# A change to a kernel

A Trainium2 kernel in Tile. Each change is traced through the code before it is run; then its result is given, and at the end why.

## The inputs

From the reference program:

~~~python
D_MODEL = 1024
BATCH = 1
SEQ = 1024
DEPTH = 2
MLA_HEADS = 8
QK_NOPE_DIM = 128
QK_ROPE_DIM = 64
V_HEAD_DIM = 128
Q_LORA_RANK = 384
KV_LORA_RANK = 256
ROPE_THETA = 10000.0
Q_BLOCK = 128
FOURIER_GROUPS = 4
FOURIER_GROUP_DIM = 128
FOURIER_WIDTH = FOURIER_GROUPS * FOURIER_GROUP_DIM
EVEN_IN_WIDTH = Q_LORA_RANK + KV_LORA_RANK + QK_ROPE_DIM + FOURIER_WIDTH
EVEN_MIX_WIDTH = MLA_HEADS * V_HEAD_DIM + FOURIER_WIDTH
SGU_CHUNK = 128
SGU_GROUPS = 8
SGU_WIDTH = 2 * D_MODEL
SGU_GROUP_DIM = SGU_WIDTH // SGU_GROUPS
D_FF = ((8 * D_MODEL + 3 * 256 - 1) // (3 * 256)) * 256
N_EVEN = (DEPTH + 1) // 2
N_ODD = DEPTH // 2
DN_ALPHA = (2 * DEPTH) ** 0.25
DN_BETA = (8 * DEPTH) ** -0.25
LN_EPS = 1e-5
RMS_EPS = 1e-6
kernel_name = "hybrid_mla_fnet_sgu_deepnorm_encoder"
_drawn_inputs = setup_inputs
def setup_inputs(seed: int = 0) -> dict:
    key = jax.random.key(seed)
    ks = jax.random.split(key, 24)
    def nrm(k, shape, scale):
        return jax.random.normal(k, shape, jnp.float32) * scale
    def gain(k, shape):
        return 1.0 + 0.02 * jax.random.normal(k, shape, jnp.float32)
    def small(k, shape):
        return 0.02 * jax.random.normal(k, shape, jnp.float32)
    E, O, L = N_EVEN, N_ODD, DEPTH
    return {
        "x": jax.random.normal(ks[0], (BATCH, SEQ, D_MODEL), jnp.float32),
        "even_w_in": nrm(ks[1], (E, D_MODEL, EVEN_IN_WIDTH), D_MODEL ** -0.5),
        "even_q_norm": gain(ks[2], (E, Q_LORA_RANK)),
        "even_w_uq": nrm(ks[3], (E, Q_LORA_RANK, MLA_HEADS * (QK_NOPE_DIM + QK_ROPE_DIM)), Q_LORA_RANK ** -0.5),
        "even_kv_norm": gain(ks[4], (E, KV_LORA_RANK)),
        "even_w_uk": nrm(ks[5], (E, KV_LORA_RANK, MLA_HEADS * QK_NOPE_DIM), KV_LORA_RANK ** -0.5),
        "even_w_uv": nrm(ks[6], (E, KV_LORA_RANK, MLA_HEADS * V_HEAD_DIM), KV_LORA_RANK ** -0.5 * DN_BETA),
        "even_w_out": nrm(ks[7], (E, EVEN_MIX_WIDTH, D_MODEL), EVEN_MIX_WIDTH ** -0.5 * DN_BETA),
        "odd_w_in": nrm(ks[8], (O, D_MODEL, 2 * SGU_WIDTH), D_MODEL ** -0.5),
        "odd_sgu_norm_g": gain(ks[9], (O, SGU_WIDTH)),
        "odd_sgu_norm_b": small(ks[10], (O, SGU_WIDTH)),
        "odd_w_spatial": nrm(ks[11], (O, SGU_GROUPS, SGU_CHUNK, SGU_CHUNK), SGU_CHUNK ** -0.5),
        "odd_b_spatial": gain(ks[12], (O, SGU_GROUPS, SGU_CHUNK)),
        "odd_w_out": nrm(ks[13], (O, SGU_WIDTH, D_MODEL), SGU_WIDTH ** -0.5 * DN_BETA),
        "mix_ln_g": gain(ks[14], (L, D_MODEL)),
        "mix_ln_b": small(ks[15], (L, D_MODEL)),
        "ffn_w_gate": nrm(ks[16], (L, D_MODEL, D_FF), D_MODEL ** -0.5),
        "ffn_w_up": nrm(ks[17], (L, D_MODEL, D_FF), D_MODEL ** -0.5 * DN_BETA),
        "ffn_w_down": nrm(ks[18], (L, D_FF, D_MODEL), D_FF ** -0.5 * DN_BETA),
        "ffn_ln_g": gain(ks[19], (L, D_MODEL)),
        "ffn_ln_b": small(ks[20], (L, D_MODEL)),
    }
def setup_inputs(seed=0):
    import zlib
    import numpy as np
    out = dict(_drawn_inputs(seed))
    spreads = {}
    factors = {'even_q_norm': 8.0,
     'even_w_uq': 5.425,
     'even_kv_norm': 8.0,
     'even_w_uk': 5.743,
     'even_w_uv': 4.923,
     'odd_sgu_norm_g': 8.0,
     'odd_sgu_norm_b': 8.0,
     'odd_b_spatial': 8.0}
    for name, (base, spread) in spreads.items():
        noise = np.random.default_rng([zlib.crc32(name.encode()), seed]).standard_normal(out[name].shape)
        drawn = base * np.exp(spread * noise) if base else spread * noise
        out[name] = __import__('jax').numpy.asarray(drawn.astype(out[name].dtype))
    for name, factor in factors.items():
        out[name] = (out[name] * factor).astype(out[name].dtype)
    return out
~~~

## The kernel

This version passes the check below. Parts that the changes do not touch are left out, as marked.

~~~python
import math
from contextlib import ExitStack
import numpy as np
import concourse.bass as bass
import concourse.tile as tile
from concourse import mybir
from concourse.masks import make_identity
F32 = mybir.dt.float32
F32R = mybir.dt.float32r
AF = mybir.ActivationFunctionType
ALU = mybir.AluOpType
AX = mybir.AxisListType
P = 128
D = 1024
S = 1024
NT = S // P
HEADS = 8
QL = 384
KVL = 256
NOPE = 128
ROPE = 64
FG = 4
FD = 128
DFF = 2816
SGU = 2048
# ... lines 26 to 31 stand in the diff
    ang = np.arange(S, dtype=np.float32)[:, None] * inv.astype(np.float32)[None, :]
    c, s = np.cos(ang).T, np.sin(ang).T
    rope_c = np.concatenate([c, c, c, c], 0).astype(np.float32)
    rope_s = np.concatenate([-s, s, -s, s], 0).astype(np.float32)
    n = np.arange(FD, dtype=np.int64)
    a = 2.0 * np.pi * ((n[:, None] * n[None, :]) % FD) / FD
    norm = 1.0 / math.sqrt(float(S) * FD)
    chan = np.concatenate([np.cos(a) * norm, np.sin(a) * norm], 1).astype(np.float32)
# ... lines 40 to 45 stand in the diff
        "t_rope_c": np.ascontiguousarray(rope_c),
        "t_rope_s": np.ascontiguousarray(rope_s),
        "t_chan": np.ascontiguousarray(chan),
# ... lines 49 to 54 stand in the diff
        self.tc, self.nc, self.a, self.out = tc, tc.nc, aps, out
        self.dump, self.upto = dump or {}, upto
        self.uid = 0
    def name(self, s):
        self.uid += 1
        return f"{s}{self.uid}"
    def pool(self, name, side, bufs=1):
        return self.tc.tile_pool(name=self.name(name), bufs=bufs, side=side, reuse_waits="tile")
    def sub(self, out, a, b):
        self.nc.vector.tensor_tensor(out, a, b, op=ALU.subtract)
    def split(self, hi, lo, src):
        self.nc.scalar.copy(hi, src)
        self.sub(lo, src, hi.bitcast(F32))
    def mm3(self, ps, l, r, start, stop):
        (lh, ll), (rh, rl) = l, r
        mm = self.nc.tensor.matmul
        mm(ps, lh, rh, start=start, stop=False)
        mm(ps, lh, rl, start=False, stop=False)
        mm(ps, ll, rh, start=False, stop=stop)
    def mm_bank(self, shape=(P, 512)):
# ... lines 75 to 91 stand in the diff
        self.wx, self.wcount = None, 0
    def more_weights(self, es, side):
        self.wx, self.wcount = es.enter_context(self.pool("wtx", side)), 0
    def wpair(self):
        pool, bufs = self.wp, self.wbufs[1]
        if self.wx is not None:
            self.wcount += 1
# ... lines 99 to 112 stand in the diff
        for k in range(8):
            nc.tensor.transpose(ps[:, k, :], src[:, k * P:(k + 1) * P], self.ident)
        hi, lo = xT[t // 4]
        c = slice((t % 4) * P, (t % 4 + 1) * P)
        self.split(hi[:, :, c], lo[:, :, c], ps)
    def xT_tiles(self, pool):
        return [tuple(pool.tile([P, 8, 512], F32R, tag=f"x{h}{b}", name=self.name("xT")) for h in "hl") for b in range(2)]
    def projT(self, ps, u, xT, tb, off=0, kn=8, width=P):
        hi, lo = u
        xh, xl = xT[tb]
        for k in range(kn):
            c = slice(off, off + width)
            self.mm3(ps, (hi[:, k, c], lo[:, k, c]), (xh[:, k, :], xl[:, k, :]), k == 0, k == kn - 1)
    def dstep(self, pages, units, first, post=None, after=None):
        nc = self.nc
        n = len(pages)
        for t in range(NT):
            for c in range(2):
                ps = self.mm_bank()
                tc_, cc = slice(t * P, (t + 1) * P), slice(c * 512, (c + 1) * 512)
                for i, ((ph, pl), (wh, wl)) in enumerate(zip(pages, units)):
                    self.mm3(ps, (ph[:, tc_], pl[:, tc_]), (wh[:, cc], wl[:, cc]), i == 0, i == n - 1)
                if first:
                    nc.vector.scalar_tensor_tensor(self.acc[t][:, cc], self.acc[t][:, cc], ALPHA, ps, ALU.mult, ALU.add)
                else:
# ... lines 138 to 149 stand in the diff
        self.nc.sync.dma_start(bt, b.partition_broadcast(P))
        return gt, bt
    def rstd_of(self, out, var, eps, mul=None):
        nc = self.nc
        n = out.shape[1]
        if mul is None:
            nc.vector.tensor_scalar(out, var, eps, None, op0=ALU.add)
# ... lines 157 to 163 stand in the diff
        rs = self.small.tile([P, 1], F32, tag="rs", name=self.name("rs"))
        for c in range(2):
# ... lines 166 to 173 stand in the diff
            self.ps = top.enter_context(tc.tile_pool(name="psum", bufs=2, space=bass.MemoryType.PSUM))
            dr = top.enter_context(tc.tile_pool(name="dram", bufs=1, space=bass.MemoryType.DRAM))
            cp = top.enter_context(self.pool("const", "left"))
            self.small = top.enter_context(self.pool("small", "left", bufs=4))
            self.ident = cp.tile([P, P], F32, name="ident")
            make_identity(nc, self.ident)
# ... lines 180 to 183 left out
            mix = [dr.tile([P, S], F32, name=f"mix{i}") for i in range(12)]
            xs = [dr.tile([P, D], F32, name=f"xs{i}") for i in range(NT)]
            self.even_front(mix)
            if self.upto <= 1:
                return
# ... lines 189 to 199 stand in the diff
                self.open_weights(top, 3, 4)
                vt = self.pool("vt", "left")
                vp = vt.__enter__()
                tpages = self.odd_front(xT2, vp)
            with ExitStack() as e2:
                self.more_weights(e2, "right")
                self.mlp_pools(e2, "right")
                for t in range(NT):
                    nc.sync.dma_start(self.acc[t], xs[t])
# ... lines 209 to 215 stand in the diff
    def dump_tiles(self, name, tiles):
        if name in self.dump:
            for i, t in enumerate(tiles):
                self.nc.sync.dma_start(self.dump[name][i * P:(i + 1) * P, :], t)
    def mlp_pools(self, es, side):
        self.hp = es.enter_context(self.pool("h", side, bufs=4))
        ap = es.enter_context(self.pool("acc", side))
        self.acc = [ap.tile([P, D], F32, name=self.name("acc")) for _ in range(NT)]
        self.gbp = es.enter_context(self.pool("gb", side))
        self.tp = es.enter_context(self.pool("mt", side, bufs=2))
    def hpair(self):
# ... lines 227 to 236 stand in the diff
            pair = lambda n: (cn.tile([P, S], F32R, name=n + "h"), cn.tile([P, S], F32R, name=n + "l"))
            cq = [pair(f"cq{i}") for i in range(3)]
            ckv = [pair(f"ckv{i}") for i in range(2)]
            kr = pair("kr")
            gq = cn.tile([P, 3], F32, name="gq")
            gkv = cn.tile([P, 2], F32, name="gkv")
            with ExitStack() as fs:
                fp = fs.enter_context(self.pool("fefo", "left"))
                fe = [fp.tile([P, 512], F32, name=f"fe{i}") for i in range(FG)]
                fo = [fp.tile([P, 512], F32, name=f"fo{i}") for i in range(FG)]
                f512 = fp.tile([P, FG], F32, name="f512")
                chan = fp.tile([P, 2, P], F32, name="chan")
# ... lines 249 to 292 stand in the diff
                        self.projT(ps1, u, xT, 1)
                        nc.scalar.copy(up, ps1)
                        rev = up[:, 511:0:-1]
                        nc.vector.tensor_tensor(fe[g][:, 1:512], ps0[:, 1:512], rev, op=ALU.add)
                        nc.vector.tensor_tensor(fo[g][:, 1:512], ps0[:, 1:512], rev, op=ALU.subtract)
# ... lines 298 to 300 left out
                    kv = self.rms(kvr, gkv, ckv, rp)
                    next(kv)
                    fold(0)
                    next(kv)
                    fold(1)
# ... lines 306 to 312 stand in the diff
                            self.projT(ps, u, xT, tb)
                            nc.scalar.copy(qr[i][:, tb * 512:(tb + 1) * 512], ps)
                    qn = self.rms(qr, gq, cq, rp)
# ... lines 316 to 320 left out
                self.fourier(fe, fo, f512, chan, mix)
            self.attention(cq, ckv, kr, rc, rs, mix)
    def rotate(self, pool, ps, c, s):
        nc = self.nc
        t = pool.tile([P, 512], F32, tag="rt", name=self.name("rt"))
        w = pool.tile([P, 512], F32, tag="rw", name=self.name("rw"))
        nc.scalar.copy(t, ps)
        for b in range(4):
            nc.sync.dma_start(w[b * 32:(b + 1) * 32, :], t[(b ^ 1) * 32:((b ^ 1) + 1) * 32, :])
        nc.gpsimd.tensor_tensor(t, t, c, op=ALU.mult)
        nc.gpsimd.tensor_tensor(w, w, s, op=ALU.mult)
        nc.vector.tensor_tensor(t, t, w, op=ALU.add)
        return t
    def rms(self, craw, gain, dst, rp):
        nc, n = self.nc, len(craw)
        sqs = []
        for tb in range(2):
# ... lines 338 to 349 left out
        pss = []
        for tb in range(2):
# ... lines 352 to 362 left out
    def fourier(self, fe, fo, f512, chan, mix):
        nc, a = self.nc, self.a
        with ExitStack() as es:
# ... lines 366 to 380 left out
            for k, src in ((0, fe), (1, fo)):
                for gr in range(FG):
                    ps = self.mm_bank((P, 4, P))
                    for st in range(4):
                        nc.tensor.matmul(ps[:, st, :], src[gr][:, st * P:(st + 1) * P], chan[:, k, :], start=True, stop=True)
                    c = slice(gr * P, (gr + 1) * P)
                    self.split(g[k][0][:, :, c], g[k][1][:, :, c], ps)
            ps = self.mm_bank()
            for gr in range(FG):
                nc.tensor.matmul(ps[0:1, gr * P:(gr + 1) * P], f512[:, gr:gr + 1], chan[:, 0, :], start=True, stop=True)
            self.split(gst[0], gst[1], ps[0:1, :])
            py = self.mm_bank((P, FG, 2))
            y512 = gp.tile([P, FG], F32, name="y512")
            asb = [gp.tile([P, 512], F32, name=self.name("asb")) for _ in range(FG)]
            for k in range(2):
# ... lines 396 to 409 stand in the diff
                        nc.tensor.matmul(acc[gr], gst[0][:, c], alt, start=False, stop=False)
                        nc.tensor.matmul(acc[gr], gst[1][:, c], alt, start=False, stop=True)
                        nc.scalar.copy(asb[gr], acc[gr])
                    for gr in range(FG):
                        c = slice(gr * P, (gr + 1) * P)
                        for st in range(4):
                            nc.tensor.matmul(py[:, gr, :], g[0][0][:, st, c], altc, start=st == 0, stop=False)
                            nc.tensor.matmul(py[:, gr, :], g[0][1][:, st, c], altc, start=False, stop=False)
                        nc.tensor.matmul(py[:, gr, :], gst[0][:, c], one, start=False, stop=False)
                        nc.tensor.matmul(py[:, gr, :], gst[1][:, c], one, start=False, stop=True)
                    nc.vector.tensor_copy(y512, py[:, :, 0])
                else:
                    for gr in range(FG):
                        y = gp.tile([P, S], F32, tag="yT", name=self.name("yT"), bufs=2)
                        self.sub(y[:, 0:512], asb[gr], acc[gr])
                        nc.vector.tensor_tensor(y[:, 1023:512:-1], asb[gr][:, 1:512], acc[gr][:, 1:512], op=ALU.add)
                        nc.vector.tensor_copy(y[:, 512:513], y512[:, gr:gr + 1])
# ... lines 427 to 455 stand in the diff
                    self.mm3(ps, (u[0][:, k, c], u[1][:, k, c]), (src[k][0][:, s], src[k][1][:, s]), k == 0, k == n - 1)
            def rope(hp, tb):
                d = st[hp]
                if tb == 0:
                    d["qs"] = [T([P, S], F32R, "qs", 3) for h in range(2)]
                s = slice(tb * 512, (tb + 1) * 512)
                ps = self.mm_bank()
                up(ps, d["ur"], 3, slice(0, P), cq, tb)
                rr = self.rotate(ap, ps, rc[:, s], rs[:, s])
                lo = T([P, 512], F32R, "rl")
                for h in range(2):
                    p = slice(h * 64, (h + 1) * 64)
                    qs = d["qs"][h]
                    self.split(qs[p, s], lo[p, :], rr[p, :])
                    o = slice((1 - h) * 64, (2 - h) * 64)
                    nc.sync.dma_start(qs.bitcast(F32)[o, s], lo.bitcast(F32)[p, :])
            def qk(hp, h, which, tb):
                d = st[hp]
                if tb == 0:
                    d[which, h] = tuple(T([P, S], F32R, f"{which}{x}{h}") for x in "hl")
                s = slice(tb * 512, (tb + 1) * 512)
                c = slice(h * P, (h + 1) * P)
                ps = self.mm_bank()
                if which == "q":
                    up(ps, d["un"], 3, c, cq, tb)
# ... lines 481 to 497 left out
            def scores(hp, h, qt):
# ... lines 499 to 503 left out
                for kb in range(2):
                    for i, (l, r) in enumerate(passes):
                        nc.tensor.matmul(sc[:, kb, :], l[:, s], r[:, kb * 512:(kb + 1) * 512], start=i == 0, stop=i == 4)
                nm = self.small.tile([P, 1], F32, tag="nm", name=self.name("nm"))
                den = self.small.tile([P, 1], F32, tag="den", name=self.name("den"))
                nc.vector.tensor_reduce(nm, sc, axis=AX.XY, op=ALU.max, negate=True)
                p = T([P, S], F32, "p", 2)
                nc.scalar.activation(p, sc.rearrange("p a b -> p (a b)"), AF.Exp, bias=nm, accum_out=den)
                nc.vector.reciprocal(den, den)
                nc.vector.tensor_scalar(p, p, den, None, op0=ALU.mult)
                d["p", h, qt] = p
            def turn(hp, h, qt):
                d = st[hp]
                if qt % 2 == 0:
                    d["pt"] = [tuple(T([P, 4, 256], F32R, f"pt{x}", 3) for x in "hl") for half in range(2)]
                p, pt = d.pop(("p", h, qt)), d["pt"]
                for half in range(2):
                    ps = self.mm_bank((P, 4, P))
                    for k in range(4):
                        kt = half * 4 + k
                        nc.tensor.transpose(ps[:, k, :], p[:, kt * P:(kt + 1) * P], self.ident)
                    o = slice((qt % 2) * P, (qt % 2 + 1) * P)
                    self.split(pt[half][0][:, :, o], pt[half][1][:, :, o], ps)
                if qt % 2 == 1:
# ... lines 528 to 544 stand in the diff
                return [lambda tb=tb, w=w: qk(hp, 1, w, tb) for w in "qk" for tb in range(2)]
            items = [(hp, h, qt) for hp in range(HEADS // 2) for h in range(2) for qt in range(NT)]
            weights(0)
# ... lines 548 to 550 left out
            for i in range(len(items) + 3):
                if i < len(items):
                    hp, h, qt = items[i]
                    if qt == 0 and h == 0:
                        side += back(hp)
                    if qt == 0 and h == 1 and hp + 1 < HEADS // 2:
                        weights(hp + 1)
                        side += front(hp + 1)
                    scores(hp, h, qt)
                    left = max(1, NT - 1 - qt)
                    for _ in range(-(-len(side) // left)):
                        side.pop(0)()
                if 1 <= i <= len(items):
                    turn(*items[i - 1])
                if i >= 3 and (i - 3) % 2 == 1:
                    hp, h, qt = items[i - 3]
                    pv(hp, h, qt // 2)
        self.dump_dram("mix", mix)
    def dump_dram(self, name, tiles):
        if name in self.dump:
            for i, t in enumerate(tiles):
# ... lines 572 to 584 stand in the diff
        groups = [order[i:i + 2] for i in range(0, 8, 2)] + [order[8:]]
# ... lines 586 to 595 stand in the diff
        self.dump_tiles("x0", self.acc)
# ... lines 597 to 607 stand in the diff
                for j, (ug, uu) in zip(js, us):
                    ps = self.s_bank()
                    self.projT(ps[:, 0, :], ug, xT, tb)
                    self.projT(ps[:, 1, :], uu, xT, tb)
                    c = slice(tb * 512, (tb + 1) * 512)
                    sg = self.tp.tile([P, 512], F32, tag="sg", name=self.name("sg"))
                    nc.scalar.activation(sg, ps[:, 0, :], AF.Silu)
# ... lines 615 to 621 stand in the diff
        gate_up((0, 1))
        done = 2
        for gi, js in enumerate(groups):
            last = gi == len(groups) - 1
            want = min(nj, js[-1] + 2)
            while done < want:
                gate_up((done,))
                done += 1
# ... lines 630 to 652 stand in the diff
                    ps = self.mm_bank((P, 256))
                    xh, xl = xT[t // 4]
                    s = slice((t % 4) * P, (t % 4 + 1) * P)
                    for k in range(8):
                        wh, wl = units[k // 4]
                        self.mm3(ps, (xh[:, k, s], xl[:, k, s]), (wh[:, k % 4, :], wl[:, k % 4, :]), k == 0, k == 7)
                    nc.scalar.activation(vpage[:, t, :], ps, AF.Gelu)
                    nc.vector.bn_stats(st[:, t, g, :], vpage[:, t, :])
            mv = T([P, NT, 2], F32, "mv")
            rstd = T([P, NT], F32, "rstd")
            for t in range(NT):
                nc.vector.bn_aggr(mv[:, t, :], st[:, t].rearrange("p g s -> p (g s)"))
            self.rstd_of(rstd, mv[:, :, 1], LN_EPS)
            tpages = []
            for g in range(8):
# ... lines 668 to 675 stand in the diff
                tpage = V().rearrange("p (j s) -> p j s", j=2)
# ... lines 677 to 683 stand in the diff
                        ut = T([P, 512], F32, "ut", 2)
                        nc.scalar.activation(ut, ps, AF.Gelu)
                        ss = self.mm_bank((P, 4, P))
                        for n in range(4):
                            nc.tensor.matmul(ss[:, n, :], vs[g][:, tb * 4 + n, jj * P:(jj + 1) * P], wsT[:, g, :], start=True, stop=True)
                        sb = T([P, 4, P], F32, "sb", 2)
                        nc.vector.tensor_tensor(sb, ss, bs[:, g, :].unsqueeze(1).broadcast_to([P, 4, P]), op=ALU.add)
                        nc.gpsimd.tensor_tensor(tpage[:, jj, tb * 512:(tb + 1) * 512], sb.rearrange("p n c -> p (n c)"), ut, op=ALU.mult)
# ... lines 692 to 704 stand in the diff
            last = gi == len(groups) - 1
            if last:
                vt.__exit__(None, None, None)
# ... lines 708 to 728 stand in the diff
        trunk(tc, aps, out)
    r = run_bass_kernel_spmd(nc, [arrays], core_ids=[0])
    return r.results[0]["out"]
~~~

## The check

Each version is built for the chip and then run in the instruction-level simulator with its race detector on. The run must end, and the outputs must be finite and agree with the reference within bounds. A version can fail by a data race, a semaphore race, a deadlock, NaN or inf, wrong values, a read of memory that it has not written, or a refusal by the build. The simulator fills memory that was never written with NaN and refuses most reads of bytes that still belong to an earlier tile. Tile gives a tile its slot at its first write; tiles of one tag take their slots in the order in which the code first writes them, while other ready work may be reordered; a deadlock over slots is found when the kernel is built. The race detector takes semaphore waits and drains, with what follows from them, as order. Queue order serves between TensorE's matmuls and transposes, except in the row-tile case below; on another engine it does not order a compute instruction's write after an earlier compute instruction's read, whatever the distance. It also counts as data races, when nothing orders them, two engines on one PSUM bank and 32-partition quadrant, reads included; two matmuls from different row tiles of one tiling mode into one bank and quadrant; and two Pool instructions in which different Q7 cores both read or both write the same 16 partitions, the cores being counted from each operand's start partition. A wait on an engine's compute instruction covers its earlier compute instructions. Most reads of SBUF or PSUM bytes last written under another tensor's name are refused, padding included.

## Change 1, to the kernel above

~~~diff
--- before.py
+++ after.py
@@ -26,6 +26,8 @@
 ALPHA = 4.0 ** 0.25
 LN_EPS = 1e-5
 RMS_EPS = 1e-6
+QUICK = 6
+LAG = 3
 SCALE = (NOPE + ROPE) ** -0.5
 def tables():
     inv = np.float32(1.0) / (np.float32(10000.0) ** (np.arange(0, ROPE, 2, dtype=np.float32) / np.float32(ROPE)))
@@ -40,6 +42,7 @@
     m = np.arange(S // 2, dtype=np.int64)
     b = 2.0 * np.pi * ((m[:, None] * m[None, :]) % S) / S
     seq = np.concatenate([np.cos(b), np.sin(b)], 0).astype(np.float32)
+    seq = seq.reshape(4, 2, P, 512).transpose(0, 2, 1, 3)
     alt = np.where(np.arange(512) % 2 == 0, 1.0, -1.0).astype(np.float32)
     altc = np.repeat(alt[:P, None], 2, axis=1)
     return {
@@ -49,6 +52,46 @@
         "t_seq": np.ascontiguousarray(seq),
         "t_alt": np.ascontiguousarray(alt[None, :]),
         "t_altc": np.ascontiguousarray(altc),
+    }
+def layouts(i):
+    c = np.ascontiguousarray
+    f = {n: np.asarray(v) for n, v in i.items()}
+    x = f["x"][0]
+    def cols(w, width=P, kn=8):
+        k, n = w.shape
+        w = w.reshape(k // (kn * P), kn, P, n // width, width).transpose(3, 0, 2, 1, 4)
+        return c(w.reshape(-1, P, kn * width))
+    w_in = f["even_w_in"][0]
+    kr = w_in[:, QL + KVL:QL + KVL + ROPE]
+    w_in = np.concatenate([w_in[:, QL:QL + KVL], kr, kr, w_in[:, :QL], w_in[:, QL + KVL + ROPE:]], 1)
+    uq = f["even_w_uq"][0].reshape(3, P, HEADS // 2, 2, NOPE + ROPE)
+    rope = uq[..., NOPE:].transpose(2, 1, 0, 3, 4).reshape(HEADS // 2, P, 384)
+    nope = uq[..., :NOPE].transpose(2, 1, 0, 3, 4).reshape(HEADS // 2, P, 768)
+    uk = f["even_w_uk"][0].reshape(2, P, HEADS // 2, 256)
+    uv = f["even_w_uv"][0].reshape(2, P, HEADS // 2, 256)
+    o_in = f["odd_w_in"][0]
+    return {
+        "x": c(x),
+        "xT": c(x.reshape(2, 512, 4, 2, P).transpose(0, 2, 4, 3, 1).reshape(2, 4, P, 1024)),
+        "w_in": cols(w_in),
+        "g_q": c(f["even_q_norm"][0].reshape(3, P).T),
+        "g_kv": c(f["even_kv_norm"][0].reshape(2, P).T),
+        "w_uqr": c(rope),
+        "w_uqn": c(nope),
+        "w_ukv": c(np.concatenate([uk, uv], 3).transpose(2, 1, 0, 3).reshape(HEADS // 2, P, 1024)),
+        "w_out": c(f["even_w_out"][0].reshape(12, P, D)),
+        "o_u": cols(o_in[:, :SGU]),
+        "o_v": cols(o_in[:, SGU:], 256, 4),
+        "o_g": c(f["odd_sgu_norm_g"][0]),
+        "o_b": c(f["odd_sgu_norm_b"][0]),
+        "o_ws": c(f["odd_w_spatial"][0].transpose(2, 0, 1).reshape(P, 8 * P)),
+        "o_bs": c(f["odd_b_spatial"][0].reshape(8 * P)),
+        "o_out": c(f["odd_w_out"][0].reshape(16, P, D)),
+        "ln_g": c(np.stack([f["mix_ln_g"], f["ffn_ln_g"]], 1)),
+        "ln_b": c(np.stack([f["mix_ln_b"], f["ffn_ln_b"]], 1)),
+        "w_gate": np.stack([cols(w) for w in f["ffn_w_gate"]]),
+        "w_up": np.stack([cols(w) for w in f["ffn_w_up"]]),
+        "w_down": c(f["ffn_w_down"].reshape(2, 22, P, D)),
     }
 class Trunk:
     def __init__(self, tc, aps, out, dump=None, upto=99):
@@ -75,17 +118,20 @@
         return self.ps.tile(list(shape), F32, tag="mm", name=self.name("mm"), bufs=4)
     def s_bank(self, shape=(P, 2, 512)):
         return self.ps.tile(list(shape), F32, tag="S", name=self.name("S"), bufs=2)
-    def raw(self, loads, n):
+    def raw(self, src):
         nraw, _, width = self.wbufs
         r = self.wp.tile([P, width], F32, tag="raw", name=self.name("raw"), bufs=nraw)
-        for view, src in loads:
-            self.nc.sync.dma_start(view(r), src)
+        r = r[:, :src.shape[1]]
+        self.nc.sync.dma_start(r, src)
         return r
-    def unit(self, loads, n):
-        r = self.raw(loads, n)
-        hi, lo = self.wpair()
-        self.split(hi[:, :n], lo[:, :n], r[:, :n])
-        return hi, lo
+    def unit(self, src, kn=None):
+        r = self.raw(src)
+        n = src.shape[1]
+        hi, lo = (t[:, :n] for t in self.wpair())
+        self.split(hi, lo, r)
+        if kn is None:
+            return hi, lo
+        return tuple(t.rearrange("p (k c) -> p k c", k=kn) for t in (hi, lo))
     def open_weights(self, es, raw, split, width=1024):
         self.wp = es.enter_context(self.pool("wts", "left"))
         self.wbufs = raw, split, width
@@ -99,14 +145,6 @@
             if self.wcount % (bufs + 1) == 0:
                 pool, bufs = self.wx, 1
         return tuple(pool.tile([P, 1024], F32R, tag=t, name=self.name(t), bufs=bufs) for t in ("whi", "wlo"))
-    def col_unit(self, w, c0, width=P, k0=0, kn=8):
-        n = kn * width
-        src = w[k0 * P:(k0 + kn) * P, c0:c0 + width].rearrange("(k p) c -> p k c", p=P)
-        hi, lo = self.unit([(lambda r: r[:, :n].rearrange("p (k c) -> p k c", k=kn), src)], n)
-        f = lambda t: t[:, :n].rearrange("p (k c) -> p k c", k=kn)
-        return f(hi), f(lo)
-    def row_unit(self, w, j):
-        return self.unit([(lambda r: r[:, :1024], w[j * P:(j + 1) * P, :])], 1024)
     def to_xT(self, src, t, xT):
         nc = self.nc
         ps = self.s_bank((P, 8, P))
@@ -138,12 +176,13 @@
                     nc.vector.tensor_tensor(self.acc[t][:, cc], self.acc[t][:, cc], ps, op=ALU.add)
             if post is not None:
                 post(t)
-                if t >= 2 and after is not None:
-                    after(t - 2)
+                if t >= LAG and after is not None:
+                    after(t - LAG)
         if after is not None:
-            after(NT - 2)
-            after(NT - 1)
-    def load_gb(self, pool, g, b):
+            for t in range(NT - LAG, NT):
+                after(t)
+    def load_gb(self, pool, layer, i):
+        g, b = self.a["ln_g"][layer, i], self.a["ln_b"][layer, i]
         gt = pool.tile([P, D], F32, tag="g", name=self.name("g"))
         bt = pool.tile([P, D], F32, tag="b", name=self.name("b"))
         self.nc.sync.dma_start(gt, g.partition_broadcast(P))
@@ -157,7 +196,7 @@
         else:
             nc.vector.tensor_scalar(out, var, mul, eps, op0=ALU.mult, op1=ALU.add)
         nc.gpsimd.tensor_tensor(out, out, self.mhalf[:, :n], op=ALU.pow)
-    def ln_tile(self, x, gb):
+    def ln_tile(self, x, gb, t):
         nc = self.nc
         st = self.small.tile([P, 2, 6], F32, tag="st", name=self.name("st"))
         mv = self.small.tile([P, 2], F32, tag="mv", name=self.name("mv"))
@@ -166,8 +205,15 @@
             nc.vector.bn_stats(st[:, c, :], x[:, c * 512:(c + 1) * 512])
         nc.vector.bn_aggr(mv, st)
         self.rstd_of(rs, mv[:, 1:2], LN_EPS)
-        nc.vector.scalar_tensor_tensor(x, x, mv[:, 0:1], gb[0], ALU.subtract, ALU.mult)
-        nc.vector.scalar_tensor_tensor(x, x, rs, gb[1], ALU.mult, ALU.add)
+        if t >= QUICK:
+            nc.vector.scalar_tensor_tensor(x, x, mv[:, 0:1], gb[0], ALU.subtract, ALU.mult)
+            nc.vector.scalar_tensor_tensor(x, x, rs, gb[1], ALU.mult, ALU.add)
+            return
+        nm = self.small.tile([P, 1], F32, tag="lm", name=self.name("lm"))
+        nc.vector.tensor_scalar(nm, mv[:, 0:1], rs, -1.0, op0=ALU.mult, op1=ALU.mult)
+        nc.scalar.activation(x, x, AF.Identity, bias=nm, scale=rs)
+        nc.vector.tensor_tensor(x, x, gb[0], op=ALU.mult)
+        nc.gpsimd.tensor_tensor(x, x, gb[1], op=ALU.add)
     def run(self):
         tc, nc, a = self.tc, self.nc, self.a
         with ExitStack() as top:
@@ -189,11 +235,11 @@
             with ExitStack() as e1:
                 xp = e1.enter_context(self.pool("xT1", "right"))
                 with ExitStack() as e2:
-                    self.open_weights(e2, 3, 5)
+                    self.open_weights(e2, 3, 6)
                     self.mlp_pools(e2, "left")
                     xT = self.out_proj(mix, xp)
                     def post(t):
-                        self.ln_tile(self.acc[t], self.gb)
+                        self.ln_tile(self.acc[t], self.gb, t)
                         nc.sync.dma_start(xs[t], self.acc[t])
                     xT2 = self.xT_tiles(xp)
                     self.ffn(0, xT, post, lambda t: self.to_xT(self.acc[t], t, xT2))
@@ -209,7 +255,7 @@
                 self.odd_out(tpages, vt)
                 xT = self.xT3
                 def post(t):
-                    self.ln_tile(self.acc[t], self.gb)
+                    self.ln_tile(self.acc[t], self.gb, t)
                     nc.sync.dma_start(self.out[0, t * P:(t + 1) * P, :], self.acc[t])
                 self.ffn(1, xT, post)
                 self.xp3.__exit__(None, None, None)
@@ -227,10 +273,9 @@
         return tuple(self.hp.tile([P, S], F32R, tag=t, name=self.name(t)) for t in ("hhi", "hlo"))
     def even_front(self, mix):
         nc, a = self.nc, self.a
-        w_in = a["even_w_in"][0]
-        C_KV, C_KR, C_F = QL, QL + KVL, QL + KVL + ROPE
+        col = lambda i: self.unit(a["w_in"][i], 8)
         with ExitStack() as keep:
-            self.open_weights(keep, 3, 3, 1152)
+            self.open_weights(keep, 4, 3)
             cn = keep.enter_context(self.pool("cn", "left"))
             rc = cn.tile([P, S], F32, name="rope_c")
             rs = cn.tile([P, S], F32, name="rope_s")
@@ -249,44 +294,43 @@
                 with ExitStack() as es:
                     xp = es.enter_context(self.pool("xT0", "right"))
                     xT = self.xT_tiles(xp)
-                    v3 = lambda r: r[:, :1024].rearrange("p (k c) -> p k c", k=8)
-                    def kr_unit():
-                        src = w_in[:, C_KR:C_KR + ROPE].rearrange("(k p) c -> p k c", p=P)
-                        hi, lo = self.unit([(lambda r: v3(r)[:, :, 0:ROPE], src), (lambda r: v3(r)[:, :, ROPE:P], src)], 1024)
-                        return v3(hi), v3(lo)
-                    with self.pool("xs", "right", bufs=4) as sp:
-                        for t in range(NT):
-                            xt = sp.tile([P, D], F32, tag="xt", name=self.name("xt"))
-                            if t < 2:
-                                for c in range(2):
-                                    nc.sync.dma_start(xt[:, c * 512:(c + 1) * 512], a["x"][0, t * P:(t + 1) * P, c * 512:(c + 1) * 512])
-                            else:
-                                nc.sync.dma_start(xt, a["x"][0, t * P:(t + 1) * P, :])
-                            self.to_xT(xt, t, xT)
-                            if t == 3:
-                                first = [self.col_unit(w_in, C_KV), self.col_unit(w_in, C_KV + P), kr_unit()]
-                    nc.scalar.dma_start(gq, a["even_q_norm"][0].rearrange("(k p) -> p k", p=P), allow_slow_non_contiguous=True)
-                    nc.scalar.dma_start(gkv, a["even_kv_norm"][0].rearrange("(k p) -> p k", p=P), allow_slow_non_contiguous=True)
-                    nc.scalar.dma_start(rc, a["t_rope_c"])
-                    nc.scalar.dma_start(rs, a["t_rope_s"])
-                    nc.scalar.dma_start(chan, a["t_chan"].rearrange("p (b c) -> p b c", b=2))
-                    nc.vector.tensor_scalar(gq, gq, SCALE, None, op0=ALU.mult)
                     rp = es.enter_context(self.pool("craw", "right"))
                     craw = lambda: rp.tile([P, S], F32, tag="craw", name=self.name("craw"), bufs=3)
+                    def load_x(tb, kc):
+                        r = self.raw(a["xT"][tb, kc]).rearrange("p (k c) -> p k c", k=2)
+                        hi, lo = xT[tb]
+                        k = slice(kc * 2, kc * 2 + 2)
+                        self.split(hi[:, k, :], lo[:, k, :], r)
+                    first = [col(0)]
+                    load_x(0, 0)
+                    load_x(0, 1)
+                    first.append(col(1))
+                    load_x(0, 2)
+                    load_x(0, 3)
+                    first.append(col(2))
+                    nc.scalar.dma_start(gq, a["g_q"])
+                    nc.scalar.dma_start(gkv, a["g_kv"])
+                    nc.vector.tensor_scalar(gq, gq, SCALE, None, op0=ALU.mult)
                     kvr = [craw(), craw()]
-                    kps = []
                     for tb in range(2):
                         c = slice(tb * 512, (tb + 1) * 512)
-                        for i, u in enumerate(first):
-                            ps = self.mm_bank()
-                            self.projT(ps, u, xT, tb)
-                            if i < 2:
-                                nc.scalar.copy(kvr[i][:, c], ps)
-                            else:
-                                rr = self.rotate(rp, ps, rc[:, c], rs[:, c])
-                                self.split(kr[0][:, c], kr[1][:, c], rr)
+                        pss = [self.mm_bank() for _ in first]
+                        for k in range(8):
+                            if tb == 1 and k % 2 == 0:
+                                load_x(1, k // 2)
+                            xh, xl = xT[tb]
+                            for ps, (hi, lo) in zip(pss, first):
+                                self.mm3(ps, (hi[:, k, :], lo[:, k, :]), (xh[:, k, :], xl[:, k, :]), k == 0, k == 7)
+                        if tb == 1:
+                            nc.scalar.dma_start(rc, a["t_rope_c"])
+                            nc.scalar.dma_start(rs, a["t_rope_s"])
+                            nc.scalar.dma_start(chan, a["t_chan"].rearrange("p (b c) -> p b c", b=2))
+                        for i in range(2):
+                            nc.scalar.copy(kvr[i][:, c], pss[i])
+                        rr = self.rotate(rp, pss[2], rc[:, c], rs[:, c])
+                        self.split(kr[0][:, c], kr[1][:, c], rr)
                     def fold(g):
-                        u = self.col_unit(w_in, C_F + g * FD)
+                        u = col(6 + g)
                         up = rp.tile([P, 512], F32, tag="fr", name=self.name("fr"), bufs=2)
                         ps0, ps1 = self.mm_bank(), self.mm_bank()
                         self.projT(ps0, u, xT, 0)
@@ -306,7 +350,7 @@
                     next(kv)
                     qr = []
                     for i in range(3):
-                        u = self.col_unit(w_in, i * P)
+                        u = col(3 + i)
                         qr.append(craw())
                         for tb in range(2):
                             ps = self.mm_bank()
@@ -396,14 +440,12 @@
                 banks = [self.s_bank() for _ in range(2)]
                 acc = [banks[gr // 2][:, gr % 2, :] for gr in range(FG)]
                 for h in range(2):
-                    r0 = k * 512 + h * 256
-                    v = lambda r: r[:, :1024].rearrange("p (k c) -> p k c", k=2)
-                    hi, lo = self.unit([(v, a["t_seq"][r0:r0 + 256, :].rearrange("(k p) c -> p k c", p=P))], 1024)
+                    u = self.unit(a["t_seq"][k * 2 + h].rearrange("p k c -> p (k c)"), 2)
                     for s2 in range(2):
                         st = h * 2 + s2
                         for gr in range(FG):
                             c = slice(gr * P, (gr + 1) * P)
-                            self.mm3(acc[gr], (g[k][0][:, st, c], g[k][1][:, st, c]), (v(hi)[:, s2, :], v(lo)[:, s2, :]), st == 0, k == 1 and st == 3)
+                            self.mm3(acc[gr], (g[k][0][:, st, c], g[k][1][:, st, c]), (u[0][:, s2, :], u[1][:, s2, :]), st == 0, k == 1 and st == 3)
                 if k == 0:
                     for gr in range(FG):
                         c = slice(gr * P, (gr + 1) * P)
@@ -427,29 +469,12 @@
                         nc.sync.dma_start(mix[8 + gr], y)
     def attention(self, cq, ckv, kr, rc, rs, mix):
         nc, a = self.nc, self.a
-        w_uq, w_uk, w_uv = a["even_w_uq"][0], a["even_w_uk"][0], a["even_w_uv"][0]
         with ExitStack() as es:
             ap = es.enter_context(self.pool("attn", "right"))
             T = lambda shape, dt, tag, bufs=1: ap.tile(shape, dt, tag=tag, name=self.name(tag), bufs=bufs)
             st = {}
             def weights(hp):
-                r = self.raw([(lambda r: r.rearrange("p (k c) -> p k c", k=3), w_uq[:, hp * 384:(hp + 1) * 384].rearrange("(k p) c -> p k c", p=P))], 1152)
-                rv = r.rearrange("p (k h c) -> p k h c", k=3, h=2)
-                un, ur = self.wpair(), self.wpair()
-                un = [t[:, :768].rearrange("p (k c) -> p k c", k=3) for t in un]
-                ur = [t[:, :384].rearrange("p (k c) -> p k c", k=3) for t in ur]
-                for h in range(2):
-                    c = slice(h * ROPE, (h + 1) * ROPE)
-                    self.split(ur[0][:, :, c], ur[1][:, :, c], rv[:, :, h, P:P + ROPE])
-                for h in range(2):
-                    c = slice(h * P, (h + 1) * P)
-                    self.split(un[0][:, :, c], un[1][:, :, c], rv[:, :, h, 0:P])
-                v = lambda r: r[:, :1024].rearrange("p (k c) -> p k c", k=2)
-                ukv = self.unit([
-                    (lambda r: v(r)[:, :, 0:256], w_uk[:, hp * 256:(hp + 1) * 256].rearrange("(k p) c -> p k c", p=P)),
-                    (lambda r: v(r)[:, :, 256:512], w_uv[:, hp * 256:(hp + 1) * 256].rearrange("(k p) c -> p k c", p=P)),
-                ], 1024)
-                st[hp] = {"un": un, "ur": ur, "ukv": [v(t) for t in ukv]}
+                st[hp] = {"ur": self.unit(a["w_uqr"][hp], 3), "un": self.unit(a["w_uqn"][hp], 3), "ukv": self.unit(a["w_ukv"][hp], 2)}
             def up(ps, u, n, c, src, tb):
                 s = slice(tb * 512, (tb + 1) * 512)
                 for k in range(n):
@@ -528,17 +553,17 @@
                     d["ptr", h, qt // 2] = pt
             def pv(hp, h, qb):
                 d = st[hp]
-                if qb == 0:
-                    d["page", h] = T([P, S], F32, "page")
+                if qb % 2 == 0:
+                    d["page", h] = T([P, 512], F32, "page")
                 page, pt = d["page", h], d.pop(("ptr", h, qb))
                 ps = self.mm_bank((P, 256))
                 vh, vl = d["v"][h]
                 for kt in range(NT):
                     ph, pl = (t[:, kt % 4, :] for t in pt[kt // 4])
                     self.mm3(ps, (vh[:, kt, :], vl[:, kt, :]), (ph, pl), kt == 0, kt == NT - 1)
-                nc.scalar.copy(page[:, qb * 256:(qb + 1) * 256], ps)
-                if qb == 3:
-                    nc.sync.dma_start(mix[hp * 2 + h], page)
+                nc.scalar.copy(page[:, (qb % 2) * 256:(qb % 2 + 1) * 256], ps)
+                if qb % 2 == 1:
+                    nc.sync.dma_start(mix[hp * 2 + h][:, (qb // 2) * 512:(qb // 2 + 1) * 512], page)
             def front(hp):
                 return [lambda: rope(hp, 0), lambda: rope(hp, 1)] + [lambda tb=tb, w=w: qk(hp, 0, w, tb) for w in "qk" for tb in range(2)] + [lambda t=t: val(hp, t) for t in range(4)]
             def back(hp):
@@ -572,13 +597,12 @@
                 self.nc.sync.dma_start(self.dump[name][i * P:(i + 1) * P, :], t)
     def out_proj(self, mix, xp):
         nc, a = self.nc, self.a
-        w = a["even_w_out"][0]
         for t in range(NT):
-            nc.sync.dma_start(self.acc[t], a["x"][0, t * P:(t + 1) * P, :])
-        gb = self.load_gb(self.gbp, a["mix_ln_g"][0], a["mix_ln_b"][0])
+            nc.sync.dma_start(self.acc[t], a["x"][t * P:(t + 1) * P, :])
+        gb = self.load_gb(self.gbp, 0, 0)
         xT = self.xT_tiles(xp)
         def post(t):
-            self.ln_tile(self.acc[t], gb)
+            self.ln_tile(self.acc[t], gb, t)
         def after(t):
             self.to_xT(self.acc[t], t, xT)
         order = [8, 9, 10, 11, 0, 1, 2, 3, 4, 5, 6, 7]
@@ -586,10 +610,10 @@
         for gi, ks in enumerate(groups):
             pages, units = [], []
             for k in ks:
-                units.append(self.row_unit(w, k))
-                r = self.raw([(lambda r: r[:, :1024], mix[k])], 1024)
+                units.append(self.unit(a["w_out"][k]))
+                r = self.raw(mix[k])
                 h = self.hpair()
-                self.split(h[0], h[1], r[:, :1024])
+                self.split(h[0], h[1], r)
                 pages.append(h)
             last = gi == len(groups) - 1
             self.dstep(pages, units, gi == 0, post if last else None, after if last else None)
@@ -597,11 +621,11 @@
         return xT
     def ffn(self, layer, xT, post, after=None):
         nc, a = self.nc, self.a
-        wg, wu, wd = a["ffn_w_gate"][layer], a["ffn_w_up"][layer], a["ffn_w_down"][layer]
-        self.gb = self.load_gb(self.gbp, a["ffn_ln_g"][layer], a["ffn_ln_b"][layer])
+        wg, wu, wd = a["w_gate"][layer], a["w_up"][layer], a["w_down"][layer]
+        self.gb = self.load_gb(self.gbp, layer, 1)
         pages = {}
         def gate_up(js):
-            us = [(self.col_unit(wg, j * P), self.col_unit(wu, j * P)) for j in js]
+            us = [(self.unit(wg[j], 8), self.unit(wu[j], 8)) for j in js]
             for j in js:
                 pages[j] = self.hpair()
             for tb in range(2):
@@ -615,7 +639,7 @@
                     nc.vector.tensor_tensor(sg, sg, ps[:, 1, :], op=ALU.mult)
                     self.split(pages[j][0][:, c], pages[j][1][:, c], sg)
         def down(js, first, last):
-            units = [self.row_unit(wd, j) for j in js]
+            units = [self.unit(wd[j]) for j in js]
             self.dstep([pages[j] for j in js], units, first, post if last else None, after if last else None)
         nj = DFF // P
         groups = [(j, j + 1) for j in range(0, nj - 4, 2)] + [tuple(range(nj - 4, nj))]
@@ -630,23 +654,18 @@
             down(js, gi == 0, last)
     def odd_front(self, xT, vp):
         nc, a = self.nc, self.a
-        w = a["odd_w_in"][0]
         with ExitStack() as es:
             op = es.enter_context(self.pool("odd", "left"))
             T = lambda shape, dt, tag, bufs=1: op.tile(shape, dt, tag=tag, name=self.name(tag), bufs=bufs)
             V = lambda: vp.tile([P, 2048], F32, tag="vt", name=self.name("vt"), bufs=9)
             bs = T([P, 8, P], F32, "bs")
-            nc.scalar.dma_start(bs, a["odd_b_spatial"][0].partition_broadcast(P))
-            wr = self.raw([(lambda r: r[:, :1024].rearrange("p (g q) -> p g q", g=8), a["odd_w_spatial"][0].rearrange("g p q -> p g q"))], 1024)
+            nc.scalar.dma_start(bs, a["o_bs"].rearrange("(g p) -> g p", g=8).partition_broadcast(P))
             wsT = T([P, 8, P], F32, "wsT")
-            ps = self.s_bank((P, 8, P))
-            for g in range(8):
-                nc.tensor.transpose(ps[:, g, :], wr[:, g * P:(g + 1) * P], self.ident)
-            nc.scalar.copy(wsT, ps)
+            nc.scalar.dma_start(wsT.rearrange("p g q -> p (g q)"), a["o_ws"])
             st = T([P, NT, 8, 6], F32, "st")
             vs = []
             for g in range(8):
-                units = [self.col_unit(w, SGU + g * 256, width=256, k0=4 * i, kn=4) for i in range(2)]
+                units = [self.unit(a["o_v"][g * 2 + i], 4) for i in range(2)]
                 vpage = V().rearrange("p (n c) -> p n c", n=NT)
                 vs.append(vpage)
                 for t in range(NT):
@@ -668,8 +687,8 @@
                 gs = T([P, 256], F32, "gs", 2)
                 bb = T([P, 256], F32, "bb", 2)
                 c = slice(g * 256, (g + 1) * 256)
-                nc.sync.dma_start(gs, a["odd_sgu_norm_g"][0, c].partition_broadcast(P))
-                nc.sync.dma_start(bb, a["odd_sgu_norm_b"][0, c].partition_broadcast(P))
+                nc.sync.dma_start(gs, a["o_g"][c].partition_broadcast(P))
+                nc.sync.dma_start(bb, a["o_b"][c].partition_broadcast(P))
                 for t in range(NT):
                     nc.vector.scalar_tensor_tensor(vs[g][:, t, :], vs[g][:, t, :], mv[:, t, 0:1], gs, ALU.subtract, ALU.mult)
                     nc.vector.scalar_tensor_tensor(vs[g][:, t, :], vs[g][:, t, :], rstd[:, t:t + 1], bb, ALU.mult, ALU.add)
@@ -677,7 +696,7 @@
                 tpages.append(tpage)
                 for jj in range(2):
                     j = g * 2 + jj
-                    u = self.col_unit(w, j * P)
+                    u = self.unit(a["o_u"][j], 8)
                     for tb in range(2):
                         ps = self.mm_bank()
                         self.projT(ps, u, xT, tb)
@@ -692,13 +711,12 @@
         return tpages
     def odd_out(self, tpages, vt):
         nc, a = self.nc, self.a
-        w = a["odd_w_out"][0]
-        gb = self.load_gb(self.gbp, a["mix_ln_g"][1], a["mix_ln_b"][1])
+        gb = self.load_gb(self.gbp, 1, 0)
         groups = [(j, j + 1) for j in range(0, 12, 2)] + [(12, 13, 14, 15)]
         for gi, js in enumerate(groups):
             pages, units = [], []
             for j in js:
-                units.append(self.row_unit(w, j))
+                units.append(self.unit(a["o_out"][j]))
                 h = self.hpair()
                 self.split(h[0], h[1], tpages[j // 2][:, j % 2, :])
                 pages.append(h)
@@ -708,21 +726,17 @@
                 self.xp3 = self.pool("xT3", "left")
                 xT = self.xT3 = self.xT_tiles(self.xp3.__enter__())
                 def post(t):
-                    self.ln_tile(self.acc[t], gb)
+                    self.ln_tile(self.acc[t], gb, t)
                 def after(t):
                     self.to_xT(self.acc[t], t, xT)
             self.dstep(pages, units, gi == 0, post if last else None, after if last else None)
 def trunk(tc, aps, out, dump=None, upto=99):
     Trunk(tc, aps, out, dump, upto).run()
-_INS = ["x", "even_w_in", "even_q_norm", "even_w_uq", "even_kv_norm", "even_w_uk", "even_w_uv", "even_w_out",
-        "odd_w_in", "odd_sgu_norm_g", "odd_sgu_norm_b", "odd_w_spatial", "odd_b_spatial", "odd_w_out",
-        "mix_ln_g", "mix_ln_b", "ffn_w_gate", "ffn_w_up", "ffn_w_down", "ffn_ln_g", "ffn_ln_b"]
 def kernel(**inputs):
     import concourse.bacc as bacc
     from concourse.bass_utils import run_bass_kernel_spmd
     nc = bacc.Bacc("TRN2", target_bir_lowering=False, num_devices=1)
-    arrays = {n: np.ascontiguousarray(inputs[n]) for n in _INS}
-    arrays.update(tables())
+    arrays = {**layouts(inputs), **tables()}
     aps = {n: nc.dram_tensor(n, v.shape, mybir.dt.from_np(v.dtype), kind="ExternalInput").ap() for n, v in arrays.items()}
     out = nc.dram_tensor("out", (1, S, D), F32, kind="ExternalOutput").ap()
     with tile.TileContext(nc) as tc:
~~~

### Trace

1. The diff, in order.
- `QUICK = 6` and `LAG = 3` are new constants.
- `tables()`: `seq` becomes [4, 128, 2, 512].
- `layouts` repacks every input on the host.
- `raw`/`unit` take one source AP; `col_unit` and `row_unit` go. Tags `raw`, `whi`, `wlo`.
- `dstep` calls `after` three tiles late; `load_gb` indexes stacked arrays.
- `ln_tile` gains a ScalarE/Pool form for t < 6 and a small tag `lm`.
- `run`: split buffers 5 to 6 in the first MLP phase.
- `even_front`: pool `wts` (4, 3) at width 1024, pool `xs` removed, `load_x`, a k-outer loop over three `mm` banks, and the DMAs into `rc`, `rs`, `chan` moved.
- `fourier`, `weights`, `pv`, `out_proj`, `ffn`, `odd_front`, `odd_out`, `kernel`: new sources; `page` becomes [128, 512].

2. Host layouts. Is `xT` right? `x.reshape(2, 512, 4, 2, P).transpose(0, 2, 4, 3, 1)` gives [tb, kc, partition, k, token], where channel = kc·256 + k·128 + p. `load_x` views 1024 columns as k=2 by 512 and fills `xT[tb]` at k = 2kc and 2kc+1, so the orientation matches what `to_xT` produced. `cols(w_in)` orders its blocks kv, kv, kr twice side by side, q three times, Fourier four times. `col(0..2)`, `col(3 + i)` and `col(6 + g)` pick exactly those.

3. Other layouts. `o_v` uses width 256 and kn 4; its index is g·2 + i, as `a["o_v"][g * 2 + i]` reads. `w_uqn` is [p, k, h, 128], so a head slice `h * P` of 256 columns is right; `w_uqr` has 128 columns per k. `w_ukv` holds uk 256 then uv 256 per k, the order of the removed loads. `o_ws` is [q, g, p], equal to the removed transposes of [p, g, q]. `t_seq[k*2+h]` holds rows k·512 + h·256 + s2·128 + p, as before. No wrong index appears here.

4. Space in the first MLP phase. Left: `wts` 12 + 24 + 24 = 60 KiB; `h` 2 tags × 4 × 4 = 32; `acc` 32; `gb` 8; `mt` 4. Right: `xT1` four tags of 16 = 64, since `xT2` reuses the tags. This totals 200 KiB. The identity adds 0.5 KiB and the visible small tags about 1 KiB. That is some 6 KiB under the 208 KiB usable; some constants are in left-out lines.

5. `even_front` slots. Do three held split units block anything? `col(0)`, `col(1)` and `col(2)` take the three `whi`/`wlo` slots. Of pool `wts`, `load_x` takes only `raw` slots, four of them, each freed after its split. The next split tile is `fold(0)`'s, after the projections that free slot 0. The `mm` tag has four slots: tb = 0 takes three, tb = 1 takes the fourth and then waits for the copies and the rotate of tb = 0, all earlier in program order. No cycle of slots forms.

6. `even_front`, accumulation order. The k-outer loop has one accumulation group in each of three separate banks, with start at k == 0 and stop at k == 7. Groups in different banks do not clear each other's written bits (the Trainium skill, PSUM page: a zero region is one bank by the quadrants written). For tb = 1, `load_x(1, k // 2)` at k = 0, 2, 4, 6 writes channels 2kc and 2kc+1 before the matmuls that read them. This closes.

7. Who writes `rc` and `rs` before their first read? They are allocated in pool `cn` by `rc = cn.tile([P, S], F32, name="rope_c")` and the like for `rs`, with no data. The old DMAs `nc.scalar.dma_start(rc, a["t_rope_c"])` stood before the tb loop and are removed. The new ones stand inside the loop, under `if tb == 1:`, after the k loop.

8. Run the loop by hand.
- Trip tb = 0: c = 0:512; 24 `mm3` calls; `if tb == 1` is false, so no DMA is issued; two copies into `kvr`; then `rr = self.rotate(rp, pss[2], rc[:, c], rs[:, c])`.
- Inside `rotate`: `nc.gpsimd.tensor_tensor(t, t, c, op=ALU.mult)` reads `rc[:, 0:512]` and `nc.gpsimd.tensor_tensor(w, w, s, op=ALU.mult)` reads `rs[:, 0:512]`.
- Trip tb = 1: c = 512:1024; the DMAs fill all 1024 columns of `rc` and `rs`; then `rotate` reads columns 512:1024.
The tb = 0 read therefore precedes every write of these tiles in traced order.

9. Can scheduling rescue it? Dependencies are drawn from the access history in code order, so the tb = 0 multiply has no earlier write to depend on. The later DMA is a write after that read and is held behind it. The tile would also gain its slot only at that later write. Could an unseen line fill the tables earlier? From the `rc` and `rs` allocations to the loop every line is printed, apart from the untouched rest of the `fefo` setup (`fe`, `fo`, `f512`, `chan`), also printed. No other DMA into `rc` or `rs` stands there. The suspicion is confirmed: [128, 512] of each table is read unwritten.

10. `chan` moves under the same `if`, but its first reader is `fourier`, well after tb = 1. `gq` is scaled after its DMA. Both are sound.

11. `ln_tile`, t < 6. `nm` = mean · rstd · -1, so `Identity(scale=rs, bias=nm)` gives (x - mean)·rstd; then gain on VectorE and bias on Pool. All operands are in SBUF, legal for Pool, and Tile orders the cross-engine steps. The values agree with the old form.

12. `dstep`: with LAG 3, `after(0)` comes at t = 3 and `after(4)` at t = 7; the tail runs 5, 6, 7. Each tile is covered once.

13. `pv`: qb = 0 and 2 open a [128, 512] page, qb = 1 and 3 store column halves 0:512 and 512:1024 of `mix`. Column slices `(qb % 2) * 256` fill it fully before the store. In `weights`, three units match three split slots, as before the change.

14. Weighing. The only fault found is the tb = 0 rotate in step 8. It is certain on every schedule and lies near the kernel's start. NaN could follow from the same bytes, but the unwritten read comes first. The forecast is a read of memory that was never written.

Verdict before the run: it reads memory that it has not written, or goes out of bounds (chance of passing: 3 in 100).

### Result

The version read memory that it had not written, or went out of bounds.

~~~text
RuntimeError: Attempt to read data for sbuf tensor rope_c_101 (id: 9) accessed memory that's uninitialized
~~~

## Trying a fix

Step 8 already found it: the refused tensor `rope_c_101` (id: 9) is `rc`, named "rope_c", read unwritten by `rotate` at tb = 0. Its fill must precede that call; issuing the moved loads at tb = 0 also covers `rs` and keeps them after the projections.

~~~diff
--- before.py
+++ after.py
@@ -322,5 +322,5 @@
                             for ps, (hi, lo) in zip(pss, first):
                                 self.mm3(ps, (hi[:, k, :], lo[:, k, :]), (xh[:, k, :], xl[:, k, :]), k == 0, k == 7)
-                        if tb == 1:
+                        if tb == 0:
                             nc.scalar.dma_start(rc, a["t_rope_c"])
                             nc.scalar.dma_start(rs, a["t_rope_s"])
~~~

Both tables are now filled in full before the first `rotate`, so Tile draws a wait from each load to the Pool multiply, and tb = 1 reads the same data. `chan` still precedes `fourier`. No tile, slot or byte is added. The remaining risk is a later fault the early stop hid, in the new layouts, the LAG order or `ln_tile`; the trace's checks of these hold, so a pass is likely. Chance of passing: 88 in 100.

The patched version passed the check.

The run confirms that loading before the first `rotate` closes the fault and that nothing hidden behind it fails the check; the patched version was not run on a chip. The patch cures the fault. It gives up placing the loads, in code order, after the projections of both trips: "keeps them after the projections" is true of tb = 0, while those of tb = 1 now follow. `chan` moves forward too, which the fault did not need.

## Why change 1 failed

The deciding rule comes from the check: for most reads of SBUF or PSUM, the bytes must be written before they are read. Tile draws the order from traced accesses, so a later load waits behind the read and cannot feed it. Before the change both loads stood ahead of the loop, which protected either trip. That the first multiply is the refused instruction is likely, since none is named. A chip would be harmed: by the code, the first 512 positions of `kr` would be rotated with leftover SBUF contents. That is not run on a chip.

The trace in hindsight. Step 8 decided it, by running the tb = 0 trip by hand; step 9 excluded an earlier writer from printed lines. Recounted: 8 × 3 = 24 `mm3` calls; 60 + 32 + 32 + 8 + 4 + 64 = 200 KiB; the `LAG` tail is 5, 6, 7. Step 4 leaves some constants to left-out lines, and step 10's first reader of `chan` rests partly on them. The patched version differs from the failing one only in this condition, so its pass settles under the check the space of step 4, the slots of step 5 and the values of steps 2, 3 and 11 to 13. The remark in step 9 on when the tile gains its slot is not tested by the message. Step 5 is false in one detail: beside the fourth `mm` slot, tb = 1 needs only two of the three that tb = 0 took, and the two copies into `kvr` free two, so it need not wait for the rotate as well. That no cycle forms is not touched by this.

To carry over. When the write that fills a tile is moved, into a loop or under a condition, run by hand the trips that come before it and find, for all the bytes they read, a write above that read in traced order.
